# A change to a kernel

A Trainium2 kernel in raw Bass. Each change is traced through the code before it is run; then its result is given, and at the end why.

## The inputs

From the reference program:

~~~python
D_MODEL = 1024
BATCH = 1
SEQ = 1024
DEPTH = 1
DEC_BATCH = 1
DEC_SEQ = 256
PAST_LEN = 128
N_ATT_HEADS = 4
ATT_HEAD_DIM = 64
ATT_V_DIM = 2 * ATT_HEAD_DIM
ROT_DIM = ATT_HEAD_DIM // 4
ROPE_THETA = 500000.0
Q_BLOCK = 128
ATT_QK_W = N_ATT_HEADS * 2 * ATT_HEAD_DIM
ATT_V_W = N_ATT_HEADS * ATT_V_DIM
HY_WIDTH = 512
FILTER_EMB = 33
FILTER_HIDDEN = 64
DECAY_TARGET = 1e-2
FAST_DECAY_PCT = 0.3
SLOW_DECAY_PCT = 1.5
N_BRANCH = 2
IN_W = 2 * ATT_QK_W + ATT_V_W + 3 * HY_WIDTH + N_BRANCH * D_MODEL
N_MEM = 256
X_HEADS = 4
X_HEAD_DIM = D_MODEL // X_HEADS
N_EXPERTS = 16
EC_CAPACITY_FACTOR = 2
EXPERT_FF = 1024
EPS = 1e-6
kernel_name = "hybrid_diffattn_hyena_ec_encoder"
F32 = jnp.float32
~~~

The reference program's inputs, by name, type and shape:

~~~text
x_prompt: float32 [1, 1024, 1024]
x_sample: float32 [1, 256, 1024]
mem_prompt: float32 [1, 256, 1024]
mem_sample: float32 [1, 256, 1024]
norm_mix: float32 [1, 1024]
w_in: float32 [1, 1024, 5120]
lambda_q1: float32 [1, 64]
lambda_k1: float32 [1, 64]
lambda_q2: float32 [1, 64]
lambda_k2: float32 [1, 64]
subln: float32 [1, 128]
w_br_attn: float32 [1, 512, 1024]
hy_conv_w: float32 [1, 3, 1536]
hy_conv_b: float32 [1, 1536]
filt_w1: float32 [1, 33, 64]
filt_b1: float32 [1, 64]
filt_w2: float32 [1, 64, 64]
filt_b2: float32 [1, 64]
filt_w3: float32 [1, 64, 1024]
filt_freq: float32 [1, 64]
filt_bias: float32 [1, 512]
w_br_hyena: float32 [1, 512, 1024]
w_out: float32 [1, 1024, 1024]
norm_x: float32 [1, 1024]
norm_mem: float32 [1, 1024]
w_xq: float32 [1, 1024, 1024]
w_xkv: float32 [1, 1024, 2048]
w_xo: float32 [1, 1024, 1024]
norm_ffn: float32 [1, 1024]
w_router: float32 [1, 1024, 16]
w_exp_gate: float32 [1, 16, 1024, 1024]
w_exp_up: float32 [1, 16, 1024, 1024]
w_exp_down: float32 [1, 16, 1024, 1024]
norm_final: float32 [1024]
~~~

## The kernel

This version passes the check below. Parts that the changes do not touch are left out, as marked.

~~~python
from contextlib import ExitStack
import numpy as np
import concourse.bass as bass
from concourse import mybir
F32 = mybir.dt.float32
U32 = mybir.dt.uint32
BF16 = mybir.dt.bfloat16
ACT = mybir.ActivationFunctionType
ALU = mybir.AluOpType
AX = mybir.AxisListType
P = 128
D = 1024
KD = D // P
LP, LS = 1024, 256
T = LP + LS
NTP, NTS = LP // P, LS // P
NT = NTP + NTS
CHUNKS = [(0, 512), (512, 512), (1024, 256)]
HEADS, DH, DV = 4, 64, 128
# ... lines 20 to 25 left out
NMEM = 256
XH, XD = 4, 256
NE, FF = 16, 1024
CP, CS = 2 * LP // NE, 2 * LS // NE
CE = CP + CS
# ... lines 31 to 37 left out
V_MIX, V_X, V_MEM, V_FFN = 0, 8, 16, 24
V_CW, V_CB, V_FB, V_SUB, V_FREQ, V_B1, V_B2 = 32, 68, 80, 84, 85, 86, 87
NV = 88
def shape_tables():
# ... lines 42 to 58 left out
    def transforms(n):
        k = 2 * np.arange(n // 2) + 1
        even, odd = np.arange(0, n, 2), np.arange(1, n, 2)
        return np.stack([
            g(np.pi * ((t[:, None] * k[None, :]) % (4 * n)) / (2 * n))
            for g, t in ((np.cos, even), (np.cos, odd), (np.sin, even), (np.sin, odd))
        ])
    def rows(m):
        kinds, n, w = m.shape
        return np.ascontiguousarray(m.reshape(kinds, n // P, P, w).transpose(2, 0, 1, 3).astype(f))
    tp, ts = transforms(LP), transforms(LS)
    back = [0, 2, 1, 3]
    inv = ROT // 2
    freq = (f(500000.0) ** (-np.arange(0, ROT, 2).astype(f) / f(ROT))).astype(f)
    ang = (np.arange(LP).astype(f)[None, :] * freq[:, None]).astype(f)
    cos, sin = np.ones((P, LP), f), np.zeros((P, LP), f)
    perm = np.zeros((P, P), f)
    for c in range(2):
        a = DH * c
        cos[a:a + inv], cos[a + inv:a + ROT] = np.cos(ang), np.cos(ang)
        sin[a:a + inv], sin[a + inv:a + ROT] = np.sin(ang), np.sin(ang)
        for d in range(inv):
            perm[a + inv + d, a + d] = -1.0
            perm[a + d, a + inv + d] = 1.0
    return {
# ... lines 84 to 90 stand in the diff
        self.eng, self.sem, self.base, self.n = eng, sem, 0, 0
    def inc(self, ins):
        ins.then_inc(self.sem, 1)
        self.n += 1
    def value(self):
        return self.base + self.n
    def wait(self):
        self.eng.wait_ge(self.sem, self.base + self.n)
    def enter(self, i, per):
        self.start, self.per = self.base + self.n, per
        self.base, self.n = i * per + (self.start - per), 0
# ... lines 102 to 108 stand in the diff
inv_mm  inv_used hz_ready wv_in v_mm v_ready lam_in  lam_sum lam_exp lam_ready
wq_in wk_in rope_in qk_mm raw_qk pm_mm  q_roped k_roped k_zero
s_mm  smax_ready exp_ready  w_ready w_tr wt_ready pv_mm o_ready
 sub_sum sub_root sub_ready sub_tr at_ready
mg_in_0 mg_in_1 mg_mm mg_sig  m_ready wo_in xr_in wo_mm x1_ready
# ... lines 114 to 120 stand in the diff
    def rows_of(p, s, t, n):
        return (p if t < n else s)[(t % n) * P:(t % n + 1) * P, :]
    x_rows = [rows_of(a["x_prompt"][0], a["x_sample"][0], t, NTP) for t in range(NT)]
    out_rows = [rows_of(out_p[0], out_s[0], t, NTP) for t in range(NT)]
    mem_rows = [rows_of(a["mem_prompt"][0], a["mem_sample"][0], t, 2) for t in range(4)]
    w_in = a["w_in"][0]
    acc = nc.dram_tensor("residual_rows", [T, D], F32, kind="Internal").ap()
    hn = nc.dram_tensor("normed_rows", [T, D], F32, kind="Internal").ap()
    acc_quarters = acc.rearrange("t (j n) -> (t j) n", j=4)
    with ExitStack() as ctx:
        sem = {n: ctx.enter_context(nc.semaphore(n)) for n in SEMS}
        arena = ctx.enter_context(nc.sbuf_tensor("arena", [P, 204 * 256], F32))
        PS = ctx.enter_context(nc.psum_tensor("banks", [P, 8, 512], F32))
        def at(kb, *dims):
            n = int(np.prod(dims))
            v = arena[:, int(kb * 256):int(kb * 256) + n]
            if len(dims) == 2:
                v = v.rearrange("p (a b) -> p a b", a=dims[0])
            if len(dims) == 3:
                v = v.rearrange("p (a b c) -> p a b c", a=dims[0], b=dims[1])
            return v
        def small(name, shape, dt=F32):
            return ctx.enter_context(nc.sbuf_tensor(name, shape, dt))
        vec, ident, perm = small("vec", [P, NV]), small("ident_sb", [P, P]), small("perm_sb", [P, P])
# ... lines 145 to 150 left out
        rw = small("rw", [P, KD, NE])
        idx_p, idx_s, idx_q = small("idx_p", [P, NE], U32), small("idx_s", [CS, NE], U32), small("idx_q", [P, NE], U32)
        gates = small("gates", [P, 2, NE])
        now_p, now_s = small("now_p", [P, 1], U32), small("now_s", [CS, 1], U32)
# ... lines 155 to 164 left out
        HACC, HAB = at(186, 2, HY), at(192, 4, HY).rearrange("p (r s) c -> p r s c", r=2)
        XS = [at(182 + 4 * i, D) for i in range(3)]
        XN = [at(194 + 4 * i, D) for i in range(2)]
# ... lines 168 to 175 left out
        V, AO, AT = at(80, NT, HY), at(60, NT, HY), at(100, HEADS, T)
        WV, COS, SIN = at(120, KD, HY), at(136, LP), at(140, LP)
        PP = [[at(120 + 8 * i + 4 * c, LP) for c in range(2)] for i in range(2)]
        WT = [at(144 + 4 * i, KD, P) for i in range(2)]
        WQ, WK = at(160, KD, P), at(164, KD, P)
        QKRAW, RT = [at(168, T), at(173, T)], at(178, T)
        QK = [[at(100 + 5 * i, T) for i in range(3)], [at(184 + 5 * i, T) for i in range(3)]]
        LAMV = at(152, 4, DH)
        SQ = at(120, NT, HY)
        MT = at(60, KD, T)
# ... lines 186 to 189 left out
        X = at(0, NT, D)
        MEMT, MS = at(40, KD, 2 * NMEM), [at(56, D), at(116, D)]
        U2T = at(136, KD, T)
        XQW, XKW = [at(100 + 8 * b, KD, P) for b in range(2)], [at(104 + 8 * b, KD, P) for b in range(2)]
        QX, KX = at(60, KD, T), at(120, KD, 2 * NMEM)
        WXV, VM = [at(176, KD, 512), at(136, KD, 512)], at(100, 4, D)
        XP, PT = [at(176 + 4 * i, XH, NMEM) for i in range(2)], [at(184 + 4 * i, 2 * XH, P) for i in range(2)]
# ... lines 197 to 206 stand in the diff
        SL = at(122, 2, CE)
        YP, YS = at(124, D), at(128, 256)
        GROW = at(130, D)
        FIN = [at(4 * t, D) for t in range(NT)]
        def blocked(dram, c0, n):
            return dram[:, bass.ds(c0, n)].rearrange("(k p) c -> p k c", p=P)
        def bank4(b):
            return PS[:, b, :].rearrange("p (a c) -> p a c", a=4)
        def wide(v, n):
            return v.unsqueeze(2).to_broadcast([v.shape[0], v.shape[1], n])
# ... lines 217 to 224 left out
        N_MEM, N_X, N_FFN = NT, NT + 4, 2 * NT + 4
        NORMED = N_FFN + NT
        tiles = [slice(t * P, (t + 1) * P) for t in range(NT)]
        def keys(i):
            return (0, LP) if i < NTP else (LP, LS)
        def w_blocks(i):
            return (2 * i if i < NTP else 2 * NTP + (i - NTP)), (2 if i < NTP else 1)
        W_HEAD = 2 * NTP + NTS
        SUB_BANKS = (2, 3, 6, 7)
        UNITS = HEADS * NT
        XORDER = list(range(NTP, NT)) + list(range(NTP))
# ... lines 236 to 241 stand in the diff
            before, groups = w_blocks(u % NT)
            return W_HEAD * (u // NT) + before, groups
        RAW_JOBS = [[(0, 0)], [(1, 0)], [(0, 1)], [(1, 1)], [(0, 2), (1, 2)]]
# ... lines 245 to 252 left out
        def _(sp):
            sp.wait_ge(sem["vec_zero"], 1)
            n_vec = 0
            for row, v, r in ((V_MIX, a["norm_mix"], 8), (V_X, a["norm_x"], 8), (V_MEM, a["norm_mem"], 8),
                              (V_FFN, a["norm_ffn"], 8), (V_CB, a["hy_conv_b"], 12), (V_FB, a["filt_bias"], 4),
                              (V_SUB, a["subln"], 1)):
                sp.dma_start(VROW[row:row + r, :], v[0].rearrange("(r c) -> r c", c=P)).then_inc(sem["vec_in"], 16)
            sp.dma_start(VROW[V_CW:V_CW + 36, :], a["hy_conv_w"][0].rearrange("k (r c) -> (k r) c", c=P)).then_inc(sem["vec_in"], 16)
            for row, v in ((V_FREQ, a["filt_freq"]), (V_B1, a["filt_b1"]), (V_B2, a["filt_b2"])):
                sp.dma_start(VROW[row:row + 1, 0:FH], v).then_inc(sem["vec_in"], 16)
            sp.dma_start(ident[:, :], a["ident"]).then_inc(sem["const_in"], 16)
            sp.dma_start(perm[:, :], a["perm"]).then_inc(sem["const_in"], 16)
            sp.dma_start(FEAT[0:EMB, :], a["feat"]).then_inc(sem["feat_in"], 16)
            sp.dma_start(W1F[0:EMB, 0:FH], a["filt_w1"][0]).then_inc(sem["feat_in"], 16)
            sp.dma_start(W2F[0:FH, 0:FH], a["filt_w2"][0]).then_inc(sem["feat_in"], 16)
            sp.dma_start(W3F[0:FH, :], a["filt_w3"][0]).then_inc(sem["feat_in"], 16)
            sp.dma_start(DEC, a["decay"]).then_inc(sem["decay_in"], 16)
            sp.dma_start(FWD, a["fwd_p"]).then_inc(sem["fwd_in"], 16)
            sp.dma_start(FWDS, a["fwd_s"].rearrange("p a b c -> p (a b) c")).then_inc(sem["fwd_in"], 16)
            sp.dma_start(rw[:, :, :], blocked(a["w_router"][0], 0, NE)).then_inc(sem["wr_in"], 16)
# ... lines 273 to 284 left out
            sp.dma_start(INV, a["inv_p"]).then_inc(sem["inv_in"], 16)
            sp.dma_start(INVS, a["inv_s"].rearrange("p a b c -> p (a b) c")).then_inc(sem["inv_in"], 16)
            sp.wait_ge(sem["dft_mm"], 40)
            for g in range(HG):
                if g == 2:
                    sp.dma_start(WV, blocked(w_in, COL_V, HY)).then_inc(sem["wv_in"], 16)
                    sp.dma_start(COS, a["rope_cos"]).then_inc(sem["rope_in"], 16)
                    sp.dma_start(SIN, a["rope_sin"]).then_inc(sem["rope_in"], 16)
# ... lines 293 to 296 left out
            for h in range(HEADS):
# ... lines 298 to 306 left out
                sp.dma_start(wa, blocked(a["w_br_attn"][0], B * P, P)).then_inc(s, 16)
                sp.dma_start(wh, blocked(a["w_br_hyena"][0], B * P, P)).then_inc(s, 16)
            sp.wait_ge(sem["q_roped"], 3 * HEADS)
# ... lines 310 to 315 stand in the diff
            sp.dma_start(WO[0], blocked(a["w_out"][0], 0, 512)).then_inc(sem["wo_in"], 16)
            with sp.Fori(1, KD // 2) as c:
                for b in range(2):
# ... lines 319 to 323 left out
            sp.dma_start(X[:, 0:NTP, :], a["x_prompt"][0].rearrange("(t p) d -> p t d", p=P)).then_inc(sem["xr_in"], 16)
            sp.dma_start(X[:, NTP:NT, :], a["x_sample"][0].rearrange("(t p) d -> p t d", p=P)).then_inc(sem["xr_in"], 16)
# ... lines 326 to 357 left out
            for t in range(NT):
                sp.wait_ge(sem["x2_ready"], X2_AT[t])
                s = "acc_out" if t < NTP else "acc_out_s"
                sp.dma_start(acc[tiles[t], :], X[:, t, :]).then_inc(sem[s], 16)
                sp.wait_ge(sem["xn_ready"], N_FFN + t + 1)
                sp.dma_start(hn[tiles[t], :], XN[t % 2]).then_inc(sem[f"hn_out_{t % 2}"], 16)
# ... lines 364 to 366 left out
            sp.wait_ge(sem["acc_out_s"], 16 * NTS)
            sp.wait_ge(sem["xo2_mm"], 2 * NT)
            sp.wait_ge(sem["rt_mm"], NT)
            expert_halves(0, True, (2, 3, 4, 5))
            sp.dma_start(GROW, a["norm_final"].unsqueeze(0).to_broadcast([P, D])).then_inc(sem["gain_in"], 16)
            with sp.Fori(1, NE) as e:
                expert_halves(e, False, range(6))
            sp.wait_ge(sem["gu_mm"], 8 * NE)
            sp.wait_ge(sem["scatter_p"], 16 * NE)
            sp.wait_ge(sem["scatter_s"], 16 * NE)
# ... lines 377 to 383 left out
        def _(pool):
            taps = Count(pool, sem["h_pool"])
            for r in range(NT):
                pool.wait_ge(sem["h_dve"], taps_at(r)[1])
                taps.inc(pool.tensor_tensor(SF[:, r, :], TAP[:, r % 2, 0, :], TAP[:, r % 2, 1, :], ALU.add))
                taps.inc(pool.tensor_tensor(DF[:, r, :], TAP[:, r % 2, 0, :], TAP[:, r % 2, 1, :], ALU.subtract))
            pool.wait_ge(sem["dft_mm"], 40)
            for n, v in enumerate(("lambda_q1", "lambda_k1", "lambda_q2", "lambda_k2")):
                pool.dma_start(LAMV[:, n, :], a[v].to_broadcast([P, DH])).then_inc(sem["lam_in"], 16)
            def gather(e, first):
                if not first:
# ... lines 395 to 406 stand in the diff
                    pool.wait_ge(sem["scatter_p"], e * 16)
                    pool.wait_ge(sem["scatter_s"], e * 16)
                pool.tensor_copy(out_p_idx[:, :], idx_p[:, bass.ds(e, 1)]).then_inc(sem["scol_ready"], 1)
                pool.tensor_copy(out_q_idx[:, :], idx_q[:, bass.ds(e, 1)]).then_inc(sem["scol_ready"], 1)
                pool.wait_ge(sem["scol_ready"], e * 2 + 2)
                pool.wait_ge(sem["y_out"], e * 3 + 3)
                pool.tensor_tensor(turn[:, :], ones[:, 0:1], ones[:, 0:1], ALU.mult)
                pool.indirect_dma_start(acc, bass.IndirectOffsetOnAxis(ap=out_p_idx[:, 0:1], axis=0), YP, None,
# ... lines 415 to 421 stand in the diff
            pool.wait_ge(sem["acc_out_s"], 16 * NTS)
            gather(0, True)
            gather(1, False)
            scatter(0, True)
            with pool.Fori(1, NE - 1) as e:
                gather(e + 1, False)
                scatter(e, False)
            scatter(NE - 1, False)
        @block.tensor
        def _(pe):
            def product(out, pairs):
                for n, (l, r) in enumerate(pairs):
                    last = pe.matmul(out, l, r, start=(n == 0), stop=(n == len(pairs) - 1))
                return last
            def wait(name, v):
                pe.wait_ge(sem[name], v)
            wait("vec_in", 16 * 11)
            wait("const_in", 32)
            pe.transpose(PS[:, 0, 0:NV], VROW[0:NV, :], ident[0:NV, 0:NV]).then_inc(sem["vec_tr"], 1)
            wait("feat_in", 64)
            wait("vec_ready", 1)
            for layer, (w, h) in enumerate(((W1F, FEAT), (W2F, H1))):
                if layer:
                    wait("sin_ready", 1)
                for n, (c0, cn) in enumerate(CHUNKS):
                    product(PS[:, n, 0:cn], [(w, h[:, c0:c0 + cn])]).then_inc(sem["mlp_mm"], 1)
            wait("sin_ready", 2)
            for r in range(NT):
# ... lines 450 to 453 left out
                product(PS[:, b + 1, :], [(H2[:, tiles[r]], W3F[:, HY:2 * HY])]).then_inc(sem["h_mm"], 1)
            wait("sums_ready", 1)
            for s in range(2):
                for g in range(HG):
                    last = product(PS[:, 0, 4 * s + g:4 * s + g + 1], [(HACC[:, s, tiles[g]], ones[:, 0:1])])
            last.then_inc(sem["norm_mm"], 1)
            def dft(q, even, odd):
# ... lines 461 to 464 left out
                for kind in (0, 2, 1, 3):
# ... lines 466 to 470 left out
                    product(PS[:, b + kind, :], pairs).then_inc(sem["dft_mm"], 1)
            wait("h_pool", 2 * NT)
            wait("fwd_in", 32)
# ... lines 474 to 476 left out
            def turn_rows(q):
                wait("xn_ready", q + 1)
                for half in range(2):
                    if q >= 1:
                        wait("ut_ready", 2 * (q - 1) + half + 1)
                    for k in range(4):
                        last = pe.transpose(PS[:, 6 + half, k * P:(k + 1) * P], XN[q % 2][:, tiles[4 * half + k]], ident[:, :])
                    last.then_inc(sem["xn_tr"], 1)
# ... lines 485 to 492 left out
            def turn_z(g):
                wait("z_ready", g + 1)
                for part, (n0, n1) in enumerate(((0, 4), (4, 8), (8, 10))):
# ... lines 496 to 499 left out
                    for r in range(n0, n1):
                        base, odd = (256 * (r % 4), r // 4) if r < NTP else (LP, r - NTP)
                        last = pe.transpose(PS[:, 6 + part % 2, (r - n0) * P:(r - n0 + 1) * P],
# ... lines 503 to 519 left out
            for g in range(HG):
# ... lines 521 to 532 left out
                for odd in range(2):
                    last = product(PS[:, 5, odd * P:(odd + 1) * P],
                                   [(KS[:, 4, 2 * odd + s, tiles[g]], INVS[:, 2 * odd + s, :]) for s in range(2)])
                last.then_inc(sem["inv_mm"], 1)
            def project_job(h, j):
# ... lines 538 to 549 left out
                for n, (part, chunk) in enumerate(RAW_JOBS[j]):
                    c0, cn = CHUNKS[chunk]
                    last = product(PS[:, job_bank(h, j), n * cn:(n + 1) * cn],
                                   [((WQ, WK)[part][:, k, :], UT[:, k, c0:c0 + cn]) for k in range(KD)])
                last.then_inc(sem["qk_mm"], 1)
            def turn_job(h, j):
# ... lines 556 to 559 left out
                for n, (part, chunk) in enumerate(TURN_JOBS[j]):
                    c0, cn = CHUNKS[chunk]
                    last = product(PS[:, job_bank(h, j), n * cn:(n + 1) * cn], [(perm[:, :], QKRAW[part][:, c0:c0 + cn])])
                last.then_inc(sem["pm_mm"], 1)
            def scores(u):
# ... lines 565 to 571 left out
                for c, kk in enumerate(both):
                    if u >= 1:
                        wait("exp_ready", 2 * (u - 1) + c + 1)
                    for n in range(0, kn, 512):
                        m = min(512, kn - n)
                        last = product(PS[:, 2 * c + n // 512, 0:m], [(q[:, tiles[i]], kk[:, k0 + n:k0 + n + m])])
                    last.then_inc(sem["s_mm"], 1)
            def turn_map(u):
                before, groups = turned(u)
                wait("w_ready", u + 1)
                for g in range(groups):
                    if u >= 1:
                        wait("wt_ready", turned(u - 1)[0] + min(g + 1, turned(u - 1)[1]))
                    for m in range(4 * g, min(4 * g + 4, keys(u % NT)[1] // P)):
                        last = pe.transpose(PS[:, 4 + g, (m % 4) * P:(m % 4 + 1) * P], PP[u % 2][0][:, tiles[m]], ident[:, :])
# ... lines 587 to 630 left out
            for q in range(3 * HEADS):
# ... lines 632 to 634 left out
                for t in range(4 * n, min(4 * n + 4, NT)):
                    last = pe.transpose(PS[:, SUB_BANKS[q % 4], (t % 4) * P:(t % 4 + 1) * P], AO[:, t, tiles[h]], ident[:, :])
# ... lines 637 to 669 left out
            def cross_project(B, b, first):
# ... lines 671 to 684 left out
                product(PS[:, 4 * b + 3, :], [(XKW[b][:, k, :], MEMT[:, k, :]) for k in range(KD)]).then_inc(sem["xb_mm"], 1)
# ... lines 686 to 692 left out
            for q in range(8):
# ... lines 694 to 697 left out
                product(PS[:, q % 4, :], [(MEMT[:, k, tiles[m]], WXV[n][:, k, :]) for k in range(KD)]).then_inc(sem["vm_mm"], 1)
            def cross_scores(i):
# ... lines 700 to 703 left out
                for hx in range(XH):
                    last = product(PS[:, 2 * (i % 2) + hx // 2, (hx % 2) * NMEM:(hx % 2 + 1) * NMEM],
                                   [(QX[:, 2 * hx + j, tiles[t]], KX[:, 2 * hx + j, m0:m0 + NMEM]) for j in range(2)])
                last.then_inc(sem["xs_mm"], 1)
            def cross_turn(i):
                wait("xp_ready", i + 1)
                for half in range(2):
                    if i >= 1:
                        wait("pt_ready", 2 * (i - 1) + half + 1)
                    for o in range(4 * half, 4 * half + 4):
                        last = pe.transpose(PS[:, 4 + half, (o % 4) * P:(o % 4 + 1) * P],
                                            XP[i % 2][:, o // 2, (o % 2) * P:(o % 2 + 1) * P], ident[:, :])
                    last.then_inc(sem["xp_tr"], 1)
            def cross_values(i):
                m0 = 0 if XORDER[i] < NTP else 2
                wait("pt_ready", 2 * i + 2)
                for half in range(2):
                    if i >= 1:
                        wait("ot_ready", 2 * (i - 1) + half + 1)
                    for o in range(4 * half, 4 * half + 4):
                        hx = o // 2
                        last = product(PS[:, 6 + half, (o % 4) * P:(o % 4 + 1) * P],
                                       [(VM[:, m0 + j, tiles[o]], PT[i % 2][:, 2 * hx + j, :]) for j in range(2)])
                    last.then_inc(sem["xo_mm"], 1)
            def cross_project_out(q):
# ... lines 729 to 731 left out
                if q >= 4:
                    wait("x2_ready", q - 3 if q < XO_PROMPT + 2 else q - 1)
                product(PS[:, xo_bank(q), :], [(OT[:, k, tiles[t]], WXO[n][:, k, :]) for k in range(KD)]).then_inc(sem["xo2_mm"], 1)
# ... lines 735 to 744 left out
                    cross_project_out(0)
                cross_turn(i)
            cross_project_out(1)
# ... lines 748 to 759 stand in the diff
                if q in X2_AT:
                    turn_rows(N_FFN + X2_AT.index(q))
                if q - 1 in X2_AT:
                    route(X2_AT.index(q - 1))
# ... lines 764 to 770 stand in the diff
                    turn_rows(N_FFN + NTP)
# ... lines 772 to 786 stand in the diff
                    wait("xet_ready", e * 3)
                for half in range(2):
                    for k in range(4 * half, 4 * half + 4):
                        last = pe.transpose(PS[:, 3 + half, (k % 4) * P:(k % 4 + 1) * P], XE[:, tiles[k]], ident[:, :])
                    last.then_inc(sem["xe_tr"], 1)
                for k in range(KD):
                    last = pe.transpose(PS[:, 5, k * CS:(k + 1) * CS], XES[:, tiles[k]], ident[0:CS, 0:CS])
                last.then_inc(sem["xe_tr"], 1)
            def gate_up(e, first):
                wait("xet_ready", e * 3 + 3)
                for f in range(FF // P):
# ... lines 798 to 800 left out
                    if not (first and f < 3):
                        wait("he_ready", e * 8 + (f - 2))
                    for part, w in enumerate((WG, WU)):
                        last = product(PS[:, f % 3, part * CE:(part + 1) * CE],
                                       [(w[f // 4][:, k, tiles[f % 4]], XET[:, k, :]) for k in range(KD)])
                    last.then_inc(sem["gu_mm"], 1)
            def down(e, first, last_one):
# ... lines 808 to 810 left out
                for n in range(2):
                    wait(f"ed{n}", e * 16 + 16)
                    product(PS[:, 6 + n, :], [(HE[:, f, 0:CP], WD[n][:, f, :]) for f in range(FF // P)]).then_inc(sem["dn_mm"], 1)
                if not last_one:
                    wait("xet_ready", e * 3 + 6)
                for f in range(FF // P):
                    for j in range(4):
                        last = pe.matmul(PS[CS * j:CS * (j + 1), 5, 0:256], HE[:, f, CP:CE],
                                         WD[j // 2][:, f, (j % 2) * 256:(j % 2 + 1) * 256],
                                         start=(f == 0), stop=(f == FF // P - 1), tile_position=(0, CS * j))
                last.then_inc(sem["dn_mm"], 1)
# ... lines 822 to 833 left out
        def _(act):
# ... lines 835 to 837 left out
            for r in range(NT):
                act.wait_ge(sem["h_dve"], taps_at(r)[1])
                if r >= 2:
                    act.wait_ge(sem["dve_step"], 14 + taps_summed(r - 2))
# ... lines 842 to 862 left out
            def raw_out(b, raw, first_bank):
                for n, off in enumerate((1, 513, LP + 3)):
                    cn = CHUNKS[n][1]
                    act.wait_ge(sem["hy_mm"], 3 * b + n + 1)
                    last = act.copy(raw[:, off:off + cn], PS[:, first_bank + n, 0:cn])
# ... lines 868 to 888 left out
            def raw_out_job(h, j):
# ... lines 890 to 893 left out
                for n, (part, chunk) in enumerate(RAW_JOBS[j]):
                    c0, cn = CHUNKS[chunk]
                    last = act.copy(QKRAW[part][:, c0:c0 + cn], PS[:, job_bank(h, j), n * cn:(n + 1) * cn])
# ... lines 897 to 999 left out
        def _(dve):
# ... lines 1001 to 1003 left out
            dve.memset(eps[:, :], EPS).then_inc(sem["vec_zero"], 1)
            dve.wait_ge(sem["vec_tr"], 1)
            dve.tensor_copy(vec[:, :], PS[:, 0, 0:NV]).then_inc(sem["vec_ready"], 1)
            dve.wait_ge(sem["vec_ready"], 1)
            c = step = Count(dve, sem["dve_step"])
# ... lines 1009 to 1025 left out
            dve.wait_ge(sem["decay_in"], 16)
            for r in range(NT):
# ... lines 1028 to 1039 left out
                into = HACC[:, r // NTP, :]
# ... lines 1041 to 1070 left out
            def scaled(q, src, stored):
                dve.wait_ge(sem["norm_act"], 2 * q + 2)
                col = slice(q % 16, q % 16 + 1)
                dve.reciprocal(stat[:, 2, col], stat[:, 1, col]).then_inc(sem["root_rec"], 1)
                if q >= 2:
                    dve.wait_ge(sem["xn_tr"], 2 * (q - 1))
                if stored and q >= N_FFN + 2:
                    dve.wait_ge(sem[f"hn_out_{q % 2}"], 16 * ((q - N_FFN) // 2))
                dve.wait_ge(sem["root_rec"], q + 1)
                dve.tensor_scalar(XN[q % 2], src, stat[:, 2, col], None, ALU.mult).then_inc(sem["xn_ready"], 1)
            def rows_in(q, dst, t, gain):
                for half in range(2):
                    dve.wait_ge(sem["xn_tr"], 2 * q + half + 1)
                    g = vec[:, gain + 4 * half:gain + 4 * half + 4]
                    dve.tensor_tensor(dst[:, 4 * half:4 * half + 4, tiles[t]], bank4(6 + half), wide(g, P), ALU.mult).then_inc(sem["ut_ready"], 1)
# ... lines 1086 to 1170 left out
                dve.wait_ge(sem["pm_mm"], 5 * h + j + 1)
# ... lines 1172 to 1242 left out
            def merged(B, b):
                for n, (c0, cn) in enumerate(CHUNKS):
# ... lines 1245 to 1249 left out
                    dve.tensor_tensor(MT[:, bass.ds(B, 1), c0:c0 + cn].rearrange("p a n -> p (a n)"), TM[:, s, 0, 0:cn], TM[:, s, 1, 0:cn],
                                      ALU.add).then_inc(sem["m_ready"], 1)
# ... lines 1252 to 1260 left out
            for q in range(2 * NT):
# ... lines 1262 to 1264 left out
                dve.tensor_tensor(dst, PS[:, q % 6, :], dst, ALU.add).then_inc(sem["x1_ready"], 1)
# ... lines 1266 to 1268 left out
            def keys_out(B, b):
                dve.wait_ge(sem["xb_mm"], B * 4 + 4)
                dve.tensor_copy(KX[:, bass.ds(B, 1), :].rearrange("p a n -> p (a n)"), PS[:, 4 * b + 3, :]).then_inc(sem["xk_ready"], 1)
# ... lines 1272 to 1281 left out
            def cross_out(i):
                for half in range(2):
                    dve.wait_ge(sem["xo_mm"], 2 * i + half + 1)
                    dve.tensor_copy(OT[:, 4 * half:4 * half + 4, tiles[XORDER[i]]], bank4(6 + half)).then_inc(sem["ot_ready"], 1)
            for i in range(NT):
# ... lines 1287 to 1291 left out
                xmax.inc(dve.tensor_reduce(r[:, 0, :], s, AX.X, ALU.max))
                xmax.wait()
                dve.tensor_scalar(r[:, 1, :], r[:, 0, :], -(XD ** -0.5), None, ALU.mult).then_inc(sem["xmax_ready"], 1)
# ... lines 1295 to 1297 left out
                dve.tensor_tensor(XP[i % 2], XP[i % 2], wide(r[:, 3, :], NMEM), ALU.mult).then_inc(sem["xp_ready"], 1)
# ... lines 1299 to 1302 left out
            def second_residual(q):
                t, n = XO_JOBS[q]
                dve.wait_ge(sem["xo2_mm"], q + 1)
                dst = X[:, t, n * 512:(n + 1) * 512]
                dve.tensor_tensor(dst, PS[:, xo_bank(q), :], dst, ALU.add).then_inc(sem["x2_ready"], 1)
            def normed_tile(t):
# ... lines 1309 to 1315 stand in the diff
                c.inc(dve.tensor_reduce(RM[:, 0, t0:t0 + n], logits, AX.X, ALU.max))
                c.wait()
                dve.tensor_tensor(lg, logits, wide(RM[:, 0, t0:t0 + n], NE), ALU.subtract).then_inc(sem["rt_low"], 1)
                dve.wait_ge(sem["rt_exp"], turn_no)
                c.inc(dve.tensor_reduce(RM[:, 1, t0:t0 + n], lg, AX.X, ALU.add))
                c.wait()
                c.inc(dve.reciprocal(RM[:, 0, t0:t0 + n], RM[:, 1, t0:t0 + n]))
# ... lines 1323 to 1337 stand in the diff
            for q in range(XO_PROMPT):
# ... lines 1339 to 1375 stand in the diff
                for half in range(2):
                    g = vec[:, V_FFN + 4 * half:V_FFN + 4 * half + 4]
                    dve.tensor_tensor(XET[:, 4 * half:4 * half + 4, 0:CP], bank4(3 + half), wide(g, P), ALU.mult).then_inc(sem["xet_ready"], 1)
                dve.tensor_tensor(XET[:, :, CP:CE], PS[:, 5, 0:KD * CS].rearrange("p (k s) -> p k s", k=KD),
                                  wide(vec[:, V_FFN:V_FFN + KD], CS), ALU.mult).then_inc(sem["xet_ready"], 1)
            def hidden(e):
                for f in range(FF // P):
                    dve.wait_ge(sem["silu_ready"], e * 8 + (f + 1))
                    dve.tensor_tensor(HE[:, f, :], SL[:, f % 2, :], PS[:, f % 3, CE:2 * CE], ALU.mult).then_inc(sem["he_ready"], 1)
            def results(e, first):
                if not first:
                    dve.wait_ge(sem["scatter_p"], e * 16)
                    dve.wait_ge(sem["scatter_s"], e * 16)
                for n in range(2):
                    dve.wait_ge(sem["dn_mm"], e * 3 + (n + 1))
                    dve.tensor_scalar(YP[:, n * 512:(n + 1) * 512], PS[:, 6 + n, :], gates[:, 0, bass.ds(e, 1)], None,
                                      ALU.mult).then_inc(sem["y_out"], 1)
                dve.wait_ge(sem["dn_mm"], e * 3 + 3)
                dve.tensor_scalar(YS, PS[:, 5, 0:256], gates[:, 1, bass.ds(e, 1)], None, ALU.mult).then_inc(sem["y_out"], 1)
# ... lines 1395 to 1405 left out
            for t in range(NT):
# ... lines 1407 to 1409 left out
                dve.scalar_tensor_tensor(FIN[t], FIN[t], stat[:, 2, t:t + 1], GROW, ALU.mult, ALU.mult).then_inc(sem["fin_ready"], 1)
# ... lines 1411 to 1427 left out
~~~

## The check

Each version is built for the chip and then run in the instruction-level simulator with its race detector on. The run must end, and the outputs must be finite and agree with the reference within bounds. A version can fail by a data race, a semaphore race, a deadlock, NaN or inf, wrong values, a read of memory that it has not written, or a refusal by the build. The simulator fills memory that was never written with NaN and refuses most reads of bytes that still belong to an earlier tile.

## Change 1, to the kernel above

~~~diff
--- before.py
+++ after.py
@@ -84,7 +84,7 @@
         "feat": feat, "decay": decay,
         "fwd_p": rows(tp), "fwd_s": rows(ts),
         "inv_p": rows(tp.transpose(0, 2, 1)[back] / LP), "inv_s": rows(ts.transpose(0, 2, 1)[back] / LS),
-        "rope_cos": cos, "rope_sin": sin, "perm": perm, "ident": np.eye(P, dtype=f),
+        "rope_cos": cos, "rope_sin": sin, "perm": perm, "ident": np.eye(P, dtype=f), "reverse": np.eye(P, dtype=f)[::-1],
     }
 class Count:
     def __init__(self, eng, sem):
@@ -102,7 +102,7 @@
     def leave(self, passes):
         assert self.n == self.per, (self.n, self.per)
         self.base, self.n = 0, self.start + passes * self.per
-SEMS = """dve_step vec_zero vec_in vec_tr vec_ready const_in feat_in decay_in fwd_in inv_in
+SEMS = """dve_step vec_zero vec_in vec_tr vec_ready const_in rev_in feat_in decay_in fwd_in inv_in
 mlp_mm  arg_ready sin_ready h_mm h_dve tap_abs sums_ready h_pool norm_mm invn_ready
 dft_mm dft_act dft_dve x_in_0 x_in_1 x_in_2 norm_act root_rec xn_ready xn_tr ut_ready
 hy_in_0 hy_in_1 hy_in_2 hy_mm raw_ready pad_zero  conv_done z_ready z_tr zt_ready
@@ -114,7 +114,7 @@
 mem_in_0 mem_in_1 wxv_in_0 wxv_in_1 vm_mm vm_ready xb_in_0 xb_in_1 xb_mm q_ready xk_ready
 xs_mm  xmax_ready xexp_ready  xp_ready xp_tr pt_ready xo_mm ot_ready
 wx_in_0 wx_in_1 xo2_mm x2_ready acc_out acc_out_s hn_out_0 hn_out_1 wr_in rt_mm  rt_low rt_exp aff_ready aff_tr
- slots_ready idx_tr idx_ready eg0 eu0 eg1 eu1 ed0 ed1 col_ready gather_p gather_s xe_tr xet_ready
+ slots_ready slots_tr sorted_ready reversed idx_tr idx_ready eg0 eu0 eg1 eu1 ed0 ed1 col_ready gather_p gather_s xe_tr xet_ready
 gu_mm silu_ready he_ready scol_ready dn_mm y_out scatter_p scatter_s gain_in
 fin_act fin_rec fin_ready fin_out""".split() + [f"fin_in_{t}" for t in range(NT // 2)]
 def encoder_kernel(nc, a, out_p, out_s):
@@ -197,10 +197,14 @@
         OT = at(136, KD, T)
         WXO = [at(40, KD, 512), at(120, KD, 512)]
         HT = at(60, KD, T)
-        LG, AF = at(176, NT, NE), at(177, T)[0:NE]
-        VAL, IDX = at(182, CE)[0:NE], at(183, CE)[0:NE].bitcast(U32)
-        SLOT_I, SLOT_V = at(184, P + CS + P)[0:NE], at(186, P + CS + P)[0:NE]
+        LG, AFP, AFS = at(176, NT, NE), at(177, LP // 2)[0:2 * NE], at(179, LS)[0:NE]
+        VALP, IDXP = at(180, CP)[0:2 * NE], at(180.5, CP)[0:2 * NE].bitcast(U32)
+        VALS, IDXS = at(181, CS)[0:NE], at(181.25, CS)[0:NE].bitcast(U32)
+        SLOT_P = at(182, CP)[0:2 * NE]
+        SLOT_I, SLOT_V = at(184, CS + P)[0:NE], at(186, CS + P)[0:NE]
         RM = at(188, 2, 16)
+        SORTED = at(189, 2, 2 * NE)
+        FIRST = at(190, 3, NE)
         WG, WU, WD = [at(0, KD, 512), at(32, KD, 512)], [at(16, KD, 512), at(48, KD, 512)], [at(64, KD, 512), at(80, KD, 512)]
         XE, XES = at(100, D), at(104, D)[0:CS]
         XET, HE = at(112, KD, CE), at(117, KD, CE)
@@ -236,6 +240,8 @@
         XO_JOBS = [(t, n) for n in range(2) for t in range(4)] + [(t, n) for t in range(4, NT) for n in range(2)]
         X2_AT = [XO_JOBS.index((t, 1)) + 1 for t in range(NT)]
         XO_PROMPT = 2 * NTP
+        def logit_slot(t):
+            return 2 * (t % 4) + t // 4 if t < NTP else t
         def xo_bank(q):
             return q % 4 if q < XO_PROMPT else q % 2
         def turned(u):
@@ -310,6 +316,8 @@
             sp.wait_ge(sem["k_roped"], 6 * HEADS)
             merge_load(0, 0)
             merge_load(1, 1)
+            sp.wait_ge(sem["pm_mm"], 5 * HEADS)
+            sp.dma_start(perm[:, :], a["reverse"]).then_inc(sem["rev_in"], 16)
             sp.wait_ge(sem["s_mm"], 2 * UNITS)
             sp.dma_start(WO[1], blocked(a["w_out"][0], 512, 512)).then_inc(sem["wo_in"], 16)
             sp.wait_ge(sem["sub_ready"], 1)
@@ -395,12 +403,17 @@
                     pool.wait_ge(sem["gather_p"], e * 16)
                     pool.wait_ge(sem["gather_s"], e * 16)
                 pool.tensor_copy(now_p[:, :], idx_p[:, bass.ds(e, 1)]).then_inc(sem["col_ready"], 1)
+                if first:
+                    pool.wait_ge(sem["col_ready"], 1)
+                    pool.indirect_dma_start(XE, None, hn, bass.IndirectOffsetOnAxis(ap=now_p[:, 0:1], axis=0)).then_inc(sem["gather_p"], 16)
+                    pool.wait_ge(sem["idx_ready"], 5)
                 pool.tensor_copy(now_s[:, :], idx_s[:, bass.ds(e, 1)]).then_inc(sem["col_ready"], 1)
                 if not first:
                     pool.wait_ge(sem["xe_tr"], e * 3)
                 pool.wait_ge(sem["col_ready"], e * 2 + 2)
                 pool.tensor_tensor(turn[:, :], ones[:, 0:1], ones[:, 0:1], ALU.mult)
-                pool.indirect_dma_start(XE, None, hn, bass.IndirectOffsetOnAxis(ap=now_p[:, 0:1], axis=0)).then_inc(sem["gather_p"], 16)
+                if not first:
+                    pool.indirect_dma_start(XE, None, hn, bass.IndirectOffsetOnAxis(ap=now_p[:, 0:1], axis=0)).then_inc(sem["gather_p"], 16)
                 pool.indirect_dma_start(XES, None, hn, bass.IndirectOffsetOnAxis(ap=now_s[:, 0:1], axis=0)).then_inc(sem["gather_s"], 16)
             def scatter(e, first):
                 if not first:
@@ -415,7 +428,7 @@
                                         compute_op=ALU.add).then_inc(sem["scatter_p"], 16)
                 pool.indirect_dma_start(acc_quarters, bass.IndirectOffsetOnAxis(ap=out_q_idx[:, 0:1], axis=0), YS, None,
                                         compute_op=ALU.add).then_inc(sem["scatter_s"], 16)
-            pool.wait_ge(sem["idx_ready"], 5)
+            pool.wait_ge(sem["idx_ready"], 2)
             pool.wait_ge(sem["hn_out_0"], 16 * NT // 2)
             pool.wait_ge(sem["hn_out_1"], 16 * NT // 2)
             pool.wait_ge(sem["acc_out"], 16 * NTP)
@@ -748,12 +761,8 @@
             cross_values(NT - 1)
             def route(t):
                 wait("ut_ready", 2 * (N_FFN + t) + 2)
-                product(PS[:, 4, t * NE:(t + 1) * NE], [(HT[:, k, tiles[t]], rw[:, k, :]) for k in range(KD)]).then_inc(sem["rt_mm"], 1)
-            def turn_affinities(t0, n, bank):
-                for t in range(t0, t0 + n):
-                    m = t - t0
-                    last = pe.transpose(PS[0:NE, bank + m // 4, (m % 4) * P:(m % 4 + 1) * P], LG[:, t, :], ident[:, :])
-                last.then_inc(sem["aff_tr"], 1)
+                s = logit_slot(t)
+                product(PS[:, 4, s * NE:(s + 1) * NE], [(HT[:, k, tiles[t]], rw[:, k, :]) for k in range(KD)]).then_inc(sem["rt_mm"], 1)
             wait("wr_in", 16)
             for q in range(2, XO_PROMPT):
                 cross_project_out(q)
@@ -764,7 +773,10 @@
             turn_rows(N_FFN + NTP - 1)
             route(NTP - 1)
             wait("aff_ready", 1)
-            turn_affinities(0, NTP, 2)
+            for m in range(NTP // 2):
+                last = pe.transpose(PS[0:2 * NE, 2, m * P:(m + 1) * P],
+                                    LG[:, 2 * m:2 * m + 2, :].rearrange("p h e -> p (h e)"), ident[:, :])
+            last.then_inc(sem["aff_tr"], 1)
             for q in range(XO_PROMPT, 2 * NT):
                 cross_project_out(q)
                 if q == X2_AT[NTP]:
@@ -772,15 +784,23 @@
             route(NTP)
             turn_rows(N_FFN + NT - 1)
             route(NT - 1)
+            wait("slots_ready", 1)
+            pe.transpose(PS[:, 3, 0:2 * NE], SLOT_P, ident[0:2 * NE, 0:2 * NE])
+            pe.transpose(PS[:, 3, 2 * NE:4 * NE], VALP, ident[0:2 * NE, 0:2 * NE]).then_inc(sem["slots_tr"], 1)
             wait("aff_ready", 2)
-            turn_affinities(NTP, NTS, 5)
-            wait("slots_ready", 1)
-            pe.transpose(PS[:, 4, 0:NE], SLOT_I[:, 0:P], ident[0:NE, 0:NE])
-            pe.transpose(PS[0:CS, 4, NE:2 * NE], SLOT_I[:, P:P + CS], ident[0:NE, 0:NE])
-            pe.transpose(PS[:, 4, 2 * NE:3 * NE], SLOT_I[:, P + CS:2 * P + CS], ident[0:NE, 0:NE])
-            pe.transpose(PS[:, 4, 3 * NE:4 * NE], SLOT_V[:, 0:P], ident[0:NE, 0:NE])
-            pe.transpose(PS[:, 4, 4 * NE:5 * NE], SLOT_V[:, P + CS:2 * P + CS], ident[0:NE, 0:NE]).then_inc(sem["idx_tr"], 1)
+            for m in range(NTS):
+                last = pe.transpose(PS[0:NE, 5, m * P:(m + 1) * P], LG[:, NTP + m, :], ident[:, :])
+            last.then_inc(sem["aff_tr"], 1)
+            wait("rev_in", 16)
+            wait("sorted_ready", 1)
+            product(PS[:, 2, 0:4 * NE], [(perm[:, :], SORTED.rearrange("p k h -> p (k h)"))]).then_inc(sem["reversed"], 1)
+            wait("slots_ready", 2)
+            pe.transpose(PS[0:CS, 4, 0:NE], SLOT_I[:, 0:CS], ident[0:NE, 0:NE])
+            pe.transpose(PS[:, 4, NE:2 * NE], SLOT_I[:, CS:CS + P], ident[0:NE, 0:NE])
+            pe.transpose(PS[:, 4, 2 * NE:3 * NE], SLOT_V[:, CS:CS + P], ident[0:NE, 0:NE]).then_inc(sem["idx_tr"], 1)
             def turn_slots(e, first):
+                if first:
+                    wait("idx_ready", 5)
                 wait("gather_p", e * 16 + 16)
                 wait("gather_s", e * 16 + 16)
                 if not first:
@@ -1309,7 +1329,7 @@
                 scaled(N_FFN + t, X[:, t, :], True)
                 rows_in(N_FFN + t, HT, t, V_FFN)
             c = step
-            def affinities(turn_no, t0, n, bank):
+            def affinities(turn_no, t0, n, bank, into):
                 dve.wait_ge(sem["rt_mm"], t0 + n)
                 logits = PS[:, 4, t0 * NE:(t0 + n) * NE].rearrange("p (t e) -> p t e", e=NE)
                 lg = LG[:, t0:t0 + n, :]
@@ -1323,15 +1343,13 @@
                 c.wait()
                 dve.tensor_tensor(lg, lg, wide(RM[:, 0, t0:t0 + n], NE), ALU.mult).then_inc(sem["aff_ready"], 1)
                 dve.wait_ge(sem["aff_tr"], turn_no)
-                for m in range(0, n, 4):
-                    w = P * min(4, n - m)
-                    c.inc(dve.tensor_copy(AF[:, (t0 + m) * P:(t0 + m) * P + w], PS[0:NE, bank + m // 4, 0:w]))
-            def largest(tok, s0, r, rounds):
+                c.inc(dve.tensor_copy(into, PS[0:into.shape[0], bank, 0:into.shape[1]]))
+            def largest(tok, val, idx, r, rounds):
+                v = val[:, 8 * r:8 * r + 8]
                 c.wait()
-                v = VAL[:, s0 + 8 * r:s0 + 8 * r + 8]
                 c.inc(dve.max(v, tok))
                 c.wait()
-                c.inc(dve.max_index(IDX[:, s0 + 8 * r:s0 + 8 * r + 8], v, tok))
+                c.inc(dve.max_index(idx[:, 8 * r:8 * r + 8], v, tok))
                 if r + 1 < rounds:
                     c.wait()
                     c.inc(dve.match_replace(tok, v, tok, -1.0))
@@ -1339,37 +1357,50 @@
                 second_residual(q)
                 if q + 1 in X2_AT:
                     normed_tile(X2_AT.index(q + 1))
-            affinities(1, 0, NTP, 2)
-            between = {2: lambda: second_residual(XO_PROMPT), 5: lambda: second_residual(XO_PROMPT + 1),
-                       6: lambda: scaled(N_FFN + NTP, X[:, NTP, :], True), 8: lambda: second_residual(XO_PROMPT + 2),
-                       9: lambda: rows_in(N_FFN + NTP, HT, NTP, V_FFN), 10: lambda: second_residual(XO_PROMPT + 3),
-                       11: lambda: scaled(N_FFN + NTP + 1, X[:, NTP + 1, :], True),
-                       12: lambda: rows_in(N_FFN + NTP + 1, HT, NTP + 1, V_FFN)}
+            affinities(1, 0, NTP, 2, AFP)
+            between = {3: lambda: second_residual(XO_PROMPT), 7: lambda: second_residual(XO_PROMPT + 1),
+                       8: lambda: scaled(N_FFN + NTP, X[:, NTP, :], True), 11: lambda: second_residual(XO_PROMPT + 2),
+                       12: lambda: rows_in(N_FFN + NTP, HT, NTP, V_FFN), 15: lambda: second_residual(XO_PROMPT + 3)}
             for r in range(CP // 8):
-                largest(AF[:, 0:LP], 0, r, CP // 8)
+                largest(AFP, VALP, IDXP, r, CP // 8)
                 if r in between:
                     between[r]()
-            affinities(2, NTP, NTS, 5)
+            c.wait()
+            dve.tensor_copy(SLOT_P, IDXP).then_inc(sem["slots_ready"], 1)
+            scaled(N_FFN + NTP + 1, X[:, NTP + 1, :], True)
+            rows_in(N_FFN + NTP + 1, HT, NTP + 1, V_FFN)
+            dve.wait_ge(sem["slots_tr"], 1)
+            dve.tensor_copy(SORTED.rearrange("p k h -> p (k h)"), PS[:, 3, 0:4 * NE]).then_inc(sem["sorted_ready"], 1)
+            affinities(2, NTP, NTS, 5, AFS)
+            dve.wait_ge(sem["reversed"], 1)
+            dve.wait_ge(sem["sorted_ready"], 1)
+            back = PS[:, 2, 0:4 * NE].rearrange("p (k h) -> p k h", k=2)
+            c.inc(dve.tensor_tensor(FIRST[:, 0, :], SORTED[:, 1, 0:NE], back[:, 1, NE:2 * NE], ALU.is_ge))
+            c.inc(dve.tensor_scalar(FIRST[:, 1, :], back[:, 0, NE:2 * NE], float(LP // 2), None, ALU.add))
+            dve.tensor_tensor(gates[:, 0, :], SORTED[:, 1, 0:NE], back[:, 1, NE:2 * NE], ALU.max).then_inc(sem["idx_ready"], 1)
+            c.wait()
+            c.inc(dve.tensor_tensor(FIRST[:, 2, :], SORTED[:, 0, 0:NE], FIRST[:, 1, :], ALU.subtract))
+            c.wait()
+            c.inc(dve.tensor_tensor(FIRST[:, 2, :], FIRST[:, 2, :], FIRST[:, 0, :], ALU.mult))
+            c.wait()
+            dve.tensor_tensor(idx_p[:, :], FIRST[:, 2, :], FIRST[:, 1, :], ALU.add).then_inc(sem["idx_ready"], 1)
             for r in range(CS // 8):
-                largest(AF[:, LP:T], CP, r, CS // 8)
+                largest(AFS, VALS, IDXS, r, CS // 8)
             c.wait()
-            c.inc(dve.tensor_copy(SLOT_I[:, 0:CE], IDX))
+            c.inc(dve.tensor_copy(SLOT_I[:, 0:CS], IDXS))
             c.wait()
-            c.inc(dve.tensor_scalar(SLOT_I[:, CP:CE], SLOT_I[:, CP:CE], float(LP), None, ALU.add))
-            c.inc(dve.tensor_copy(SLOT_V[:, 0:CP], VAL[:, 0:CP]))
+            c.inc(dve.tensor_scalar(SLOT_I[:, 0:CS], SLOT_I[:, 0:CS], float(LP), None, ALU.add))
             c.wait()
             for j in range(4):
-                o = CE + CS * j
-                c.inc(dve.tensor_scalar(SLOT_I[:, o:o + CS], SLOT_I[:, CP:CE], 4.0, float(j), ALU.mult, ALU.add))
-                c.inc(dve.tensor_copy(SLOT_V[:, o:o + CS], VAL[:, CP:CE]))
+                o = CS * (j + 1)
+                c.inc(dve.tensor_scalar(SLOT_I[:, o:o + CS], SLOT_I[:, 0:CS], 4.0, float(j), ALU.mult, ALU.add))
+                c.inc(dve.tensor_copy(SLOT_V[:, o:o + CS], VALS))
             c.wait()
-            dve.memset(RM[:, :, :], 0.0).then_inc(sem["slots_ready"], 1)
+            dve.memset(RM[:, 0, 0:1], 0.0).then_inc(sem["slots_ready"], 1)
             dve.wait_ge(sem["idx_tr"], 1)
-            dve.tensor_copy(idx_p[:, :], PS[:, 4, 0:NE]).then_inc(sem["idx_ready"], 1)
-            dve.tensor_copy(idx_s[:, :], PS[0:CS, 4, NE:2 * NE]).then_inc(sem["idx_ready"], 1)
-            dve.tensor_copy(idx_q[:, :], PS[:, 4, 2 * NE:3 * NE]).then_inc(sem["idx_ready"], 1)
-            for s in range(2):
-                dve.tensor_copy(gates[:, s, :], PS[:, 4, (3 + s) * NE:(4 + s) * NE]).then_inc(sem["idx_ready"], 1)
+            dve.tensor_copy(idx_s[:, :], PS[0:CS, 4, 0:NE]).then_inc(sem["idx_ready"], 1)
+            dve.tensor_copy(idx_q[:, :], PS[:, 4, NE:2 * NE]).then_inc(sem["idx_ready"], 1)
+            dve.tensor_copy(gates[:, 1, :], PS[:, 4, 2 * NE:3 * NE]).then_inc(sem["idx_ready"], 1)
             dve.wait_ge(sem["idx_ready"], 5)
             def slots_in(e):
                 dve.wait_ge(sem["xe_tr"], e * 3 + 3)
~~~

### Trace

1. The hunks, in order.
 - The tables gain `"reverse"`, a row-reversed 128×128 identity. `SEMS` gains `rev_in`, `slots_tr`, `sorted_ready`, `reversed`.
 - The scratch at 176–191 KB is re-cut: AFP, AFS, VALP, IDXP, VALS, IDXS, SLOT_P, smaller SLOT_I and SLOT_V, SORTED, FIRST.
 - `logit_slot` permutes prompt logits in bank 4.
 - SP reloads `perm` with `reverse` after `pm_mm` 20.
 - Pool starts the first XE gather at `idx_ready` 2 and the sample one at 5.
 - PE: 32-row prompt transposes into bank 2, slot transposes into bank 3, sample affinities into bank 5, reversal product into bank 2, remaining slots into bank 4, and a new wait in `turn_slots`.
 - DVE: two-half top-k, merge, and sample top-k afterwards.

2. Scratch layout.
 - AFP holds 512 words, 177–179. AFS holds 256 words, 179–180. VALP is 180–180.5 and IDXP 180.5–181.
 - VALS is 181–181.125, IDXS 181.25–181.375, SLOT_P 182–182.5.
 - SLOT_I and SLOT_V hold 160 words each, at 184 and 186. RM is 188–188.125, SORTED (64 words) 189–189.25, FIRST (48 words) 190–190.1875. LG, 160 words, ends at 176.625.
 - No two overlap. `int(180.5 * 256)` = 46208 and `int(181.25 * 256)` = 46400 are whole words.
 - The printed older owners are XP (176–184), PT (184–192) and XS. PT[1], 188–192, is read last by `cross_values(9)`. DVE writes SORTED only after `second_residual`, which waits on `xo2_mm`, a later PE product. Closed for the printed names; some view definitions are left out.

3. Does the permuted logit order put the right token in each row and column?
 - `logit_slot`: t=0→0, t=4→1, t=1→2, t=5→3, t=3→6, t=7→7, t=8→8, t=9→9. This is a permutation of 0..9.
 - Transpose m takes `LG[:, 2 * m:2 * m + 2, :]`: 32 contiguous columns, row h·16+e, tile m+4h. It lands in columns m·128 on of `PS[0:2 * NE, 2, ...]`.
 - Half h therefore holds tokens 512h to 512h+511 in order, and a local index plus 512h is the token. The softmax runs over e per slot, so slot order does not matter to it. Closed.

4. Bank 2 and bank 3 reuse.
 - `xo_bank(14)` = 2 and `xo_bank(15)` = 3. DVE consumes both in `second_residual` before `affinities(1, ...)`, and PE writes bank 2 after `wait("aff_ready", 1)`.
 - From q = 16 the output banks are 0 and 1. Bank 3 gets the slot transposes after `slots_ready` 1.
 - Bank 2 gets the reversal product after `sorted_ready` 1, long after the AFP copy, whose count the first `c.wait()` in `largest` covers. Closed.

5. Does the new interleaving deadlock PE and DVE?
 - `X2_AT[8]` = 18. PE: `cross_project_out(18)` needs `x2_ready` 17, which DVE gives at r=3. `turn_rows(N_FFN + 8)` needs `scaled` at r=8, which needs x2 count 18, given at r=7.
 - At r=11 `second_residual(18)` needs `xo2_mm` 19, issued before that `turn_rows`. At r=12 `rows_in` needs those transposes. PE q=19 needs `x2_ready` 18, already given. At r=15 `second_residual(19)` gets 20.
 - DVE then posts `slots_ready` 1, and does `scaled` and `rows_in` for tile 9. PE does `route(8)`, `turn_rows`, `route(9)`, then the slot transposes. DVE's `slots_tr` wait is met.
 - DVE copies SORTED and enters `affinities(2, ...)` with `rt_mm` 10 met. PE transposes on `aff_ready` 2 and posts `aff_tr` 2. PE then has `rev_in`, `sorted_ready` and posts `reversed`. DVE's sample rounds lead to `slots_ready` 2 and then `idx_tr`. No cycle.

6. The reload of `perm`. The printed reader is `turn_job`, whose `pm_mm` count reaches 5·4 = 20. DVE's `5 * h + j + 1` wait agrees with five jobs a head. `sp.wait_ge(sem["pm_mm"], 5 * HEADS)` therefore follows the last read; the Trainium skill's TensorE page says matmuls complete in program order. PE waits `rev_in` 16, a full single DMA count. SP had already waited `k_roped` 24, so the new wait adds no cycle.

7. Is the merge arithmetic right?
 - Sixteen rounds of eight give 128 sorted values per half. SORTED is [rank, kind, half·16+e], with kind 0 the index and kind 1 the value.
 - The reversal matrix is symmetric, so lhsT.T equals it; row i of `back` is rank 127−i.
 - max(a[i], b[127−i]) over i gives the top 128 of two descending lists. FIRST 0 is the mask, FIRST 1 is b's index + 512, and idx = (a − F1)·mask + F1. For mask 1 this is a, otherwise F1. Both are integers under 1024, exact in fp32.
 - At equality the lower half wins. Gates use the same pairing. Rank order no longer descends, but gather, gate and scatter share the row, so sums are unchanged.

8. Ordering and operands of the merge. Each tensor_tensor has at most one PSUM input (`back`) beside SBUF `SORTED`; the PSUM page allows one. `sorted_ready` is waited before SORTED is read on DVE. FIRST 0 and 1 are counted and waited before FIRST 2, its in-place product is waited, and then idx_p is formed. SLOT_P is copied after a `c.wait()` covering the last max_index, and VALP's final max was waited inside `largest`.

9. `idx_ready` counts: gates 0 makes 1, idx_p makes 2, then idx_s, idx_q, gates 1 make 5, all on DVE, which is strict FIFO. Pool at 2 thus has idx_p. It reads idx_s after the wait for 5, and idx_q later still.

10. Early XE gather.
 - `now_p` copy gives `col_ready` 1, waited before the DMA. `now_s` then gives 2 = e·2+2. For e=1 the wait is 4. Per gather there is still one `gather_p` and one `gather_s`; the `if not first` avoids a duplicate.
 - XE (100–104) overlaps VM, whose last reader precedes all x2 work; Pool waits `acc_out_s`, which follows it. HT ends at 100. The missing `turn` operation writes nothing the DMA reads. Closed.

11. Sample slots. SLOT_I 0:32 is index + 1024; blocks at 32, 64, 96, 128 hold 4·(index + 1024) + j, ending at 160. `SLOT_V[:, 0:32]` is unwritten, but only 32:160 is transposed. Bank 4 was last read as logits before `rt_low`. Three transposes and three copies match.

12. `turn_slots` writes banks 3, 4, 5 only after `idx_ready` 5, so DVE's bank 4 copies are done. The SORTED copy and the AFS copy came earlier on DVE. `gate_up` uses bank 2 after `xet_ready`, behind the `back` reads.

13. The inputs wiring for `reverse` and the ACT exponent are in left-out lines. No fault was found. The riskiest new access is the first XE gather ahead of the sample routing; `pool.wait_ge(sem["idx_ready"], 2)` with `pool.wait_ge(sem["col_ready"], 1)` closes it. The forecast is a pass.

Verdict before the run: it passes the check (chance of passing: 87 in 100).

### Result

The version passed the check.

## Why change 1 passed

A near version failed with a data race:

~~~text
PsumBankConflict: PSUM bank conflict (core 0): PE WRITE(banks) and the earlier DVE READ(banks) both use PSUM bank 4, partitions 0-31, and nothing orders them: the earlier instruction is DVE instruction #1140 and engine PE is only synchronized with DVE instructions through #1139.
Prior Instruction I-8763 : DVE TensorCopy out=[dt.float32@gates_set+16:[[32, 128], [1, 16]]] in=[dt.float32@banks_set+2080:[[4096, 128], [1, 16]]]  update:S[idx_ready]++1
[cut]
~~~

From that version to this one (the hunks that bear on the fault; 2 others are left out):

~~~diff
--- before.py
+++ after.py
@@ -404,4 +404,8 @@
                     pool.wait_ge(sem["gather_s"], e * 16)
                 pool.tensor_copy(now_p[:, :], idx_p[:, bass.ds(e, 1)]).then_inc(sem["col_ready"], 1)
+                if first:
+                    pool.wait_ge(sem["col_ready"], 1)
+                    pool.indirect_dma_start(XE, None, hn, bass.IndirectOffsetOnAxis(ap=now_p[:, 0:1], axis=0)).then_inc(sem["gather_p"], 16)
+                    pool.wait_ge(sem["idx_ready"], 5)
                 pool.tensor_copy(now_s[:, :], idx_s[:, bass.ds(e, 1)]).then_inc(sem["col_ready"], 1)
                 if not first:
@@ -424,5 +429,5 @@
                 pool.indirect_dma_start(acc_quarters, bass.IndirectOffsetOnAxis(ap=out_q_idx[:, 0:1], axis=0), YS, None,
                                         compute_op=ALU.add).then_inc(sem["scatter_s"], 16)
-            pool.wait_ge(sem["idx_ready"], 4)
+            pool.wait_ge(sem["idx_ready"], 2)
             pool.wait_ge(sem["hn_out_0"], 16 * NT // 2)
             pool.wait_ge(sem["hn_out_1"], 16 * NT // 2)
@@ -795,4 +800,6 @@
             pe.transpose(PS[:, 4, 2 * NE:3 * NE], SLOT_V[:, CS:CS + P], ident[0:NE, 0:NE]).then_inc(sem["idx_tr"], 1)
             def turn_slots(e, first):
+                if first:
+                    wait("idx_ready", 5)
                 wait("gather_p", e * 16 + 16)
                 wait("gather_s", e * 16 + 16)
~~~

The near version broke on PSUM bank 4. The fifth `idx_ready` copy, `gates[:, 1, :]` from `PS[:, 4, 2 * NE:3 * NE]`, reads it on DVE, and the first `turn_slots` overwrites it through `PS[:, 3 + half, ...]` with half = 1.

The near run's message names that read and a PE write of bank 4; the PE instruction itself is cut, and `turn_slots` is PE's next printed write of that bank. Its earlier read starts at `banks_set+2080`, which is 4·512 + 32, bank 4 from column `2 * NE`, and writes `gates_set+16`. There Pool waited only for `idx_ready` 4 before gathering, and PE learned of DVE through the gathers. That matches "only synchronized with DVE instructions through #1139", one short of #1140.

This version puts `wait("idx_ready", 5)` on PE under `if first` ahead of the transposes. Pool's `pool.wait_ge(sem["idx_ready"], 5)` before the sample gather gives a second path, since PE also waits `gather_s`. Of the five, the early prompt gather at `idx_ready` 2 needs only `idx_p`, which is increment 2; increment 1 is `gates[:, 0, :]`.

The deciding rule is in the message and on the skill's PSUM page: a PE write and a DVE read of one bank and quadrant must be ordered, even at different columns.

On a chip. No chip run of this version is shown, and a pass in the simulator leaves that open.

The trace in hindsight. The forecast was right. Step 12 decided it, with the count in step 9: `turn_slots` writes "only after `idx_ready` 5".

Step 2 is false: "The printed older owners are XP (176–184), PT (184–192) and XS." `WXV[0]` (176–192), `RT` (178–183), `QKRAW[1]` (173–178), `QK[1]` (184–199) and `HACC` from 186 are printed too.

Step 13 ranks the early XE gather as the riskiest access; the near run shows the bank 4 overwrite closed by step 12 to be the place that breaks.

Step 10 is false where it says of VM "whose last reader precedes all x2 work": PE issues `cross_project_out(0)` and `cross_project_out(1)` before `cross_values(NT - 1)`, which still reads VM. Its conclusion stands, since `acc_out_s` follows the last x2 products, which PE issues after that read.

Step 2 leaves views unseen and step 13 leaves the `reverse` wiring and ACT's exponent unseen; the pass settles these in the simulator.

To carry over. When a change lets a consumer start on fewer increments of a shared semaphore, check that the PE write reusing the PSUM bank still waits for the last increment, including the one from a copy whose result that consumer does not need.
